# A change to a kernel

A Trainium2 kernel in Tile. Each change is traced through the code before it is run; then its result is given, and at the end why.

## The inputs

From the reference program:

~~~python
D_MODEL = 1024
BATCH = 1
SEQ = 256
DEPTH = 2
DEC_BATCH = 1
DEC_SEQ = 1024
PAST_LEN = 512
GRID_W = 64
N_REC = (DEPTH + 1) // 2
N_ATT = DEPTH // 2
POOL_WIDTH = D_MODEL // 2
POOL_WINDOWS = (2, 4, 8, 16)
POOL_GROUPS = len(POOL_WINDOWS)
POOL_GROUP_DIM = POOL_WIDTH // POOL_GROUPS
REC_WIDTH = D_MODEL // 2
REC_HEAD_DIM = 128
REC_HEADS = REC_WIDTH // REC_HEAD_DIM
CHUNK = 16
REC_IN_WIDTH = 2 * POOL_WIDTH + 5 * REC_WIDTH
REC_OUT_IN = POOL_WIDTH + REC_WIDTH
ATT_HEAD_DIM = 128
ATT_HEADS = D_MODEL // ATT_HEAD_DIM
ATT_KV_HEADS = 2
ATT_WIDTH = ATT_HEADS * ATT_HEAD_DIM
KV_WIDTH = ATT_KV_HEADS * ATT_HEAD_DIM
ATT_IN_WIDTH = 2 * ATT_WIDTH + 2 * KV_WIDTH
AXIS_DIM = ATT_HEAD_DIM // 2
Q_BLOCK = 128
ROPE_THETA = 10000.0
EPS = 1e-6
F_MIN = 1e-6
kernel_name = "hybrid_pool_hgrn2_gqa_prefix_diffusion_step"
_drawn_inputs = setup_inputs
def setup_inputs(seed: int = 0) -> dict:
    key = jax.random.key(seed)
    ks = jax.random.split(key, 21)
    f32 = jnp.float32
    def nrm(k, shape, scale):
        return jax.random.normal(k, shape, f32) * scale
    D = D_MODEL
    return {
        "x_prompt": nrm(ks[0], (BATCH, SEQ, D), 1.0),
        "x_sample": nrm(ks[1], (DEC_BATCH, DEC_SEQ, D), 1.0),
        "c": nrm(ks[2], (DEC_BATCH, D), 1.0),
        "state_hgrn": nrm(ks[3], (DEC_BATCH, N_REC, 2, REC_HEADS, REC_HEAD_DIM, REC_HEAD_DIM), 0.5),
        "cache_k": nrm(ks[4], (DEC_BATCH, N_ATT, PAST_LEN, ATT_KV_HEADS, ATT_HEAD_DIM), 1.0),
        "cache_v": nrm(ks[5], (DEC_BATCH, N_ATT, PAST_LEN, ATT_KV_HEADS, ATT_HEAD_DIM), 1.0),
        "c_ctx": nrm(ks[6], (D,), 1.0),
        "ada_w": nrm(ks[7], (DEPTH, D, 3 * D), 0.5 * D ** -0.5),
        "ada_b": nrm(ks[8], (DEPTH, 3 * D), 0.02),
        "norm_pre": 1.0 + nrm(ks[9], (DEPTH, D), 0.05),
        "norm_post": 1.0 + nrm(ks[10], (DEPTH, D), 0.05),
        "rec_w_in": nrm(ks[11], (N_REC, D, REC_IN_WIDTH), D ** -0.5),
        "rec_lb_logits": nrm(ks[12], (N_REC, 2, REC_WIDTH), 0.1),
        "rec_head_norm": 1.0 + nrm(ks[13], (N_REC, REC_HEAD_DIM), 0.05),
        "pool_w": nrm(ks[14], (N_REC, POOL_GROUPS, POOL_GROUP_DIM, POOL_GROUP_DIM), POOL_GROUP_DIM ** -0.5),
        "pool_scale": 1.0 + nrm(ks[15], (N_REC, POOL_WIDTH), 0.05),
        "rec_w_out": nrm(ks[16], (N_REC, REC_OUT_IN, D), REC_OUT_IN ** -0.5),
        "att_w_in": nrm(ks[17], (N_ATT, D, ATT_IN_WIDTH), D ** -0.5),
        "att_q_norm": 1.0 + nrm(ks[18], (N_ATT, ATT_HEAD_DIM), 0.05),
        "att_k_norm": 1.0 + nrm(ks[19], (N_ATT, ATT_HEAD_DIM), 0.05),
        "att_w_out": nrm(ks[20], (N_ATT, ATT_WIDTH, D), ATT_WIDTH ** -0.5),
    }
def setup_inputs(seed=0):
    import zlib
    import numpy as np
    out = dict(_drawn_inputs(seed))
    spreads = {}
    factors = {'state_hgrn': 8.0,
     'norm_post': 2.858,
     'rec_head_norm': 4.735,
     'pool_scale': 5.469,
     'att_q_norm': 8.0}
    for name, (base, spread) in spreads.items():
        noise = np.random.default_rng([zlib.crc32(name.encode()), seed]).standard_normal(out[name].shape)
        drawn = base * np.exp(spread * noise) if base else spread * noise
        out[name] = __import__('jax').numpy.asarray(drawn.astype(out[name].dtype))
    for name, factor in factors.items():
        out[name] = (out[name] * factor).astype(out[name].dtype)
    return out
~~~

## The kernel

This version passes the check below. Parts that the changes do not touch are left out, as marked.

~~~python
from contextlib import ExitStack
import concourse.bass as bass
import concourse.tile as tile
from concourse import mybir
from concourse._compat import with_exitstack
F32 = mybir.dt.float32
F32R = mybir.dt.float32r
I32 = mybir.dt.int32
U8 = mybir.dt.uint8
AF = mybir.ActivationFunctionType
ALU = mybir.AluOpType
AX = mybir.AxisListType
PSUM = bass.MemoryType.PSUM
DRAM = bass.MemoryType.DRAM
P = 128
D = 1024
KC = D // P
LAT = 1024
CTX = 256
TILES = ((0, 512), (512, 512), (1024, 256))
EPS = 1e-6
F_MIN = 1e-6
WINDOWS = (2, 4, 8, 16)
HEADS = 4
LEVELS = (1, 2, 4, 8, 16, 32, 64)
QHEADS = 8
HD = 128
PAST = 512
SCALE = HD ** -0.5
WPRI = 3000
VSPLIT = 7
VLEFT = 1
XC_STEP = 4
X0_STEP = 7
# ... lines 35 to 41 stand in the diff
G_ORDER = (((0,), range(8)), ((2,), range(4)), ((2, 1), range(4, 8)), ((1,), range(4)))
MID_PB = 5
MID_P0 = 5
MID_A2 = 6
MID_PRI = 300
FPRI2 = 2000
POST_US = 3.2
POST_PC = (5.0, 5.0, 2.0)
FIN_ORDER = (((0,), range(8)), ((1, 2), range(2)), ((1,), range(2, 8)), ((2,), range(2, 8)))
# ... lines 51 to 57 stand in the diff
LOAD_AHEAD = 6
GATE_STEP = 2.6
GATE_US = 8.0
WIN_US = 14.0
SPLIT_AHEAD = 3
RSQRT_SEED = float(0x5F3759DF)
@with_exitstack
def kernel_body(
    ctx: ExitStack,
    tc: tile.TileContext,
    xT, cT, ada, ada_b, npre, npost, w0, lb, hnorm, pool_w, pool_s, w0o,
    w1q, w1g, w1o, qn, kn, ck, cv, st, ident_d, masks_d, rope_c, rope_s, edge_d,
    yT, nst, nk, nv,
):
    nc = tc.nc
    V, A, G, T = nc.vector, nc.scalar, nc.gpsimd, nc.tensor
    dma = nc.sync.dma_start
    cp = ctx.enter_context(tc.tile_pool(name="cp", bufs=1))
    dp = ctx.enter_context(tc.tile_pool(name="dp", bufs=1, space=DRAM))
    def const(name, src, shape):
        t = cp.tile(shape, F32, tag=name, name=name)
        dma(t, src)
        return t
    c_raw = const("c_raw", cT, [P, KC, 2])
    ident = const("ident", ident_d, [P, P])
    adab = const("adab", ada_b, [P, 2, 24])
    pre = const("pre", npre, [P, 2, KC])
    lbt = const("lbt", lb, [P, 8])
    late_consts = []
    def later(name, src, shape):
        t = cp.tile(shape, F32, tag=name, name=name)
        late_consts.append((t, src))
        return t
    post = later("post", npost, [P, 2, KC])
    hn = later("hn", hnorm, [P, 1])
    ps_t = later("ps_t", pool_s, [P, 4])
    inv_d = cp.tile([P, 1], F32, tag="inv_d", name="inv_d")
    V.memset(inv_d, 1.0 / D)
# ... lines 96 to 117 left out
    cat_d = [
        [[dp.tile([P, n], F32, tag=f"cat{l}_{k}_{i}", name=f"cat{l}_{k}_{i}") for i, (_, n) in enumerate(TILES)]
         for k in range(KC)] for l in range(2)
    ]
    x1_d = [[dp.tile([P, n], F32, tag=f"x1_{k}_{i}", name=f"x1_{k}_{i}") for i, (_, n) in enumerate(TILES)] for k in range(KC)]
    g_d = [[dp.tile([P, n], F32, tag=f"g_{k}_{i}", name=f"g_{k}_{i}") for i, (_, n) in enumerate(TILES)] for k in range(KC)]
    q_d = [[dp.tile([P, n], F32, tag=f"q_{k}_{i}", name=f"q_{k}_{i}") for i, (_, n) in enumerate(TILES)] for k in range(KC)]
    small = ctx.enter_context(tc.tile_pool(name="small", bufs=3))
    def rsqrt_cols(src, n, scale):
        v = small.tile([P, 16], F32, tag="rs_v", name="rs_v")[:, :n]
        V.tensor_scalar(v, src, scale, EPS, op0=ALU.mult, op1=ALU.add)
# ... lines 129 to 131 left out
        for _ in range(3):
# ... lines 133 to 213 left out
    def prenorm_apply(l, i, xs, pb, hh, hl, tp, ks=range(KC)):
        n = TILES[i][1]
        s = seq_of(i)
        for k in ks:
            t = tp.tile([P, 512], F32, tag="ht", name="ht")[:, :n]
            V.scalar_tensor_tensor(t, xs[k], a_pre[l][:, k, s : s + 1], pb[:, :n], op0=ALU.mult, op1=ALU.mult)
            A.activation(hh[k], t, AF.Identity, bias=mod[l][:, k, s : s + 1])
            V.scalar_tensor_tensor(hl[k], t, mod[l][:, k, s : s + 1], hh[k].bitcast(F32), op0=ALU.add, op1=ALU.subtract)
    def alloc_h(pool, l, lazy=False):
        def high_slot(i, k, dtype=F32R):
            return pool.tile([P, TILES[i][1]], dtype, tag=f"hh{i}_{k}", name=f"hh{l}_{i}_{k}")
        hh = [[None if lazy else high_slot(i, k) for k in range(KC)] for i in range(len(TILES))]
        hl = [[None] * KC for _ in TILES]
        def low_slot(i, k, dtype):
            return pool.tile([P, TILES[i][1]], dtype, tag=f"hl{i}_{k}", name=f"hl{l}_{i}_{k}")
        return hh, hl, low_slot, high_slot
    wp = ctx.enter_context(tc.tile_pool(name="wp", bufs=1))
    def raw_w(src, name="w_raw"):
        raw = wp.tile([P, 512], F32, tag="wr", name=name, bufs=3)
        dma(raw, src)
# ... lines 234 to 244 left out
    hp0_cm = tc.tile_pool(name="hp0", bufs=1)
    hp0 = hp0_cm.__enter__()
    hh, hl, low0, _ = alloc_h(hp0, 0)
    class Issue:
# ... lines 249 to 256 left out
        def run(self):
            while self.tasks or self.fills:
                best = None
                for t in self.tasks:
                    ok = t[0]() if callable(t[0]) else t[0] <= self.clock
                    if ok and (best is None or t[1] < best[1]):
                        best = t
                if best is not None:
                    r = next(best[2], None)
                    if r is None:
                        self.tasks.remove(best)
                    else:
                        best[0] = r if callable(r) else self.clock + r
                    continue
                r = "end"
                while self.fills and r == "end":
                    r = next(self.fills[0], "end")
                    if r == "end":
                        self.fills.pop(0)
                if r == "end" or r == "blocked":
                    later = [t[0] for t in self.tasks if not callable(t[0]) and t[0] > self.clock]
                    if later:
                        self.clock = min(later)
                    elif self.tasks or self.fills:
                        assert r == "end" and not self.tasks, "no task can go on"
    def mm(out, lhsT, rhs, start, stop):
        T.matmul(out, lhsT, rhs, start=start, stop=stop)
        n = 1
        for x in out.shape[1:]:
            n *= x
        iss.spend(max(n, 256) / 2370.0 if lhsT.dtype == F32R else max(n, 128) / 600.0)
    def transpose(out, src):
        T.transpose(out, src, ident)
        iss.spend(0.11)
    def load_half(w, src, half, pri=WPRI, **kw):
        with tc.high_priority(offset=pri):
            raw = raw_w(src[:, half * 512 : (half + 1) * 512])
            hi, lo = split_w(raw, **kw)
        w[0].extend(hi[:, k * P : (k + 1) * P] for k in range(4))
        w[1].extend(lo[:, k * P : (k + 1) * P] for k in range(4))
    def load_w(src, pri=WPRI, **kw):
        w = [], []
# ... lines 299 to 307 stand in the diff
            mm(ps, w[1][k], rh[k], False, k == KC - 1)
            if k < KC - 1:
                yield 0
        done(ps)
        yield 0
    def chunk_fills(chunks, load, first=None):
        w = first[0] if first else load(chunks[0][0])
        for j, (src, cond, tiles) in enumerate(chunks):
            while not cond():
                yield "blocked"
            nxt = load(chunks[j + 1][0]) if j + 1 < len(chunks) else None
            for make in tiles:
                yield from make(w)
            w = nxt
    iss = Issue()
    ch, cl = [[[None] * KC for _ in TILES] for _ in range(2)]
    def cat_split(i, k, raw, lo_eng):
        n = TILES[i][1]
        ch[i][k] = hp0.tile([P, n], F32R, tag=f"hh{i}_{k}", name=f"ch{i}_{k}")
        cl[i][k] = hp0.tile([P, n], F32R, tag=f"hl{i}_{k}", name=f"cl{i}_{k}")
        A.copy(ch[i][k], raw)
        lo_eng.tensor_tensor(cl[i][k], raw, ch[i][k].bitcast(F32), op=ALU.subtract)
    cat_raw, w_mid = [], []
# ... lines 331 to 339 stand in the diff
        masks = rp.tile([P, 7, P], U8, tag="masks", name="masks")
        ORDER = (1, 0, 2)
        seen = set()
        def has(*keys):
            return lambda: all(k in seen for k in keys)
        def r1(tag, i):
            return rp.tile([P, TILES[i][1]], F32, tag=f"{tag}_{i}", name=f"{tag}_{i}")
        def r2(tag, i):
            return rp.tile([P, 2, TILES[i][1]], F32, tag=f"{tag}_{i}", name=f"{tag}_{i}")
        def silu_evac(ps, out):
            A.activation(out, ps, AF.Sigmoid)
            V.tensor_tensor(out, ps, out, op=ALU.mult)
        def halves(ap, h):
            v = ap.rearrange("p (b two h) -> p b two h", two=2, h=h)
            return v[:, :, 0, :], v[:, :, 1, :]
        def cut(t, off, ln, lev):
            x = t[:, 0, off : off + ln]
            gap = t.ap[1][0]
            return bass.AP(x.tensor, x.offset, [list(x.ap[0]), [2 * lev, ln // (2 * lev)], [lev + gap, 2], [1, lev]])
        Q, F, VT, GT, GP, U, GOT = {}, {}, {}, {}, {}, {}, {}
        def levels(h, i):
            n = TILES[i][1]
            nch = n // P
            yield has(("f", h, 1, i), ("out", h - 1, i)) if h else has(("f", h, 1, i))
            q, f = Q[i], F[i]
            k2 = r2("K2", i)
            for d in range(2):
                G.tensor_scalar(k2[:, d, :], f[:, d, :], -1.0, 1.0, op0=ALU.mult, op1=ALU.add)
            kd = r1("KC", i)
            G.tensor_tensor(kd, k2[:, 0, :], k2[:, 1, :], op=ALU.add)
            q2 = r2("Q2", i)
            V.tensor_tensor(q2[:, 0, :], q, f[:, 1, :], op=ALU.mult)
            V.tensor_tensor(q2[:, 1, :], q, f[:, 0, :], op=ALU.mult)
            am = r1("A", i)
            yield KD_US if h else KD0_US
            pl = lv.tile([P, 512], F32, tag="lv", name="lv_d")[:, :n]
            for c in range(nch):
                s = slice(c * P, (c + 1) * P)
                mm(pl[:, s], kd[:, s], q[:, s], True, True)
            A.copy(am, pl)
            tt, off = f, 0
            def kcopy(lev):
                kc = r1("KC", i)
# ... lines 383 to 389 stand in the diff
                    s = slice(c * P, (c + 1) * P)
                    mm(pl[:, s].rearrange("p (b two h) -> p b two h", two=2, h=lev), kc[:, s],
                       cut(q2, c * P, P, lev), True, True)
                nb = n // (2 * lev)
                gap = tt.ap[1][0]
                x = cut(k2, 0, n, lev)
                t0 = tt[:, 0, 1:2]
                tk = bass.AP(t0.tensor, t0.offset, [list(t0.ap[0]), [2, nb], [gap - 1, 2], [0, lev]])
                V.tensor_tensor(x, x, tk, op=ALU.mult)
                if lev < 64:
                    kc = kcopy(2 * lev)
                shp = [P, nb, lev]
                x = halves(q2[:, 1, :], lev)[1]
                V.tensor_tensor(x, x, halves(tt[:, 0, :], 1)[0].to_broadcast(shp), op=ALU.mult)
                x = halves(q2[:, 0, :], lev)[0]
                V.tensor_tensor(x, x, halves(tt[:, 1, :], 1)[1].to_broadcast(shp), op=ALU.mult)
                if lev == 1:
                    t2 = q.rearrange("p (d b) -> p d b", d=2)
                elif lev < 64:
                    t2 = f[:, :, off : off + nb]
                    off += nb
                else:
                    t2 = small.tile([P, 2, 4], F32, tag="tot", name="tot", bufs=6)[:, :, :nb]
                v = tt.rearrange("p d (b two) -> p d b two", two=2)
                V.tensor_tensor(t2, v[:, :, :, 0], v[:, :, :, 1], op=ALU.mult)
                tt = t2
                am_, pl_ = [t_.rearrange("p (c t) -> p c t", t=P) for t_ in (am, pl)]
                if lev >= 32:
                    for r in range(0, P, lev):
                        c0 = r ^ lev
                        A.copy(am_[r : r + lev, :, c0 : c0 + lev], pl_[r : r + lev, :, c0 : c0 + lev])
                else:
                    V.copy_predicated(am_, masks[:, li, :].unsqueeze(1).to_broadcast([P, nch, P]), pl_)
                if lev < 64:
                    yield LEV_US
            GOT[h, i] = (k2, q2, am, tt)
            seen.add(("got", h, i))
        def vtrans(h, i):
# ... lines 428 to 430 left out
            pt = ms.tile([P, 512], F32, tag="ms", name="vtp")[:, :n]
# ... lines 432 to 434 left out
            seen.add(("v", h, i))
        def s_tile(tag):
            return rp.tile([P, P], F32, tag=tag, name=tag, bufs=6 if tag == "SF" else 9)
        def step(s_prev, a_col, u, tag):
            s_new = s_tile(tag)
            with tc.high_priority(offset=FPRI):
                if s_prev is None:
# ... lines 442 to 445 left out
        def out(h, i, sf, sb):
            n = TILES[i][1]
            nch = n // P
            _, q2, am, _ = GOT[h, i]
            yield has(("g", h, i))
            yield lambda: len([x for x in seen if x[0] == "sq"]) < 2
            v, g = VT[i], GT[i]
            seen.add(("sq", h, i))
            po = ms.tile([P, 512], F32, tag="ms", name="po")[:, :n]
            for c in range(nch):
                s = slice(c * P, (c + 1) * P)
                ops = [(v[:, s], am[:, s])]
                if sf[c] is not None:
                    ops.append((sf[c], q2[:, 1, s]))
                if sb[c] is not None:
# ... lines 461 to 467 left out
            seen.add(("out", h, i))
# ... lines 469 to 472 left out
            seen.discard(("sq", h, i))
# ... lines 474 to 476 left out
            pb = ms.tile([P, 512], F32, tag="ms", name="pb")[:, :n]
# ... lines 478 to 482 left out
            seen.add(("g_used", h, i))
        def finish(h):
            sf = [None] * 10
            sb = [None] * 10
            if h:
                yield has(*[("out", h - 1, i) for i in range(3)])
# ... lines 489 to 492 left out
            def update(i, d):
# ... lines 494 to 496 left out
                pt = ms.tile([P, 512], F32, tag="ms", name="kt_p")[:, :n]
# ... lines 498 to 504 left out
                pu = ms.tile([P, 512], F32, tag="ms", name="u_p")[:, :n]
# ... lines 506 to 521 left out
            yield has(("got", h, 1), ("v", h, 1))
            yield FIN_US
            back(1, (yield from update(1, 1)))
            uf1 = rp.tile([P, 512], F32, tag="UF", name="UF")
            A.copy(uf1, (yield from update(1, 0)))
            yield has(("got", h, 0), ("v", h, 0))
            back(0, (yield from update(0, 1)))
            fwd(0, (yield from update(0, 0)))
            yield 1.0
            iss.spawn(1, out(h, 0, sf[0:4], sb[0:4]))
            yield has(("out", h, 0))
# ... lines 533 to 535 left out
            yield has(("got", h, 2), ("v", h, 2))
            tot = GOT[h, 2][3]
            uf = yield from update(2, 0)
            sf[9] = step(None, None, uf[:, 0:P], "SF")
            fin_f = step(sf[9], tot[:, 0, 1:2], uf[:, P : 2 * P], "SF")
            ub = yield from update(2, 1)
# ... lines 542 to 551 left out
        def pool_tail(g):
            w = WINDOWS[g]
            hw = w // 2
            yield has(*[("u", g, i) for i in range(3)])
            u = U[0]
            E_ = G if g else V
            for i in (0, 1, 2):
                n = TILES[i][1]
                src, st_, tog = u[:, pos[i] - hw : pos[i] + n + hw - 1], 1, 0
                span = n + w - 1
                while st_ < w:
                    span -= st_
                    b = rp.tile([P, 528], F32, tag=f"pb{tog}", name=f"pb{tog}")[:, :span]
                    E_.tensor_tensor(b, src[:, :span], src[:, st_ : st_ + span], op=ALU.add)
                    src, st_, tog = b, st_ * 2, 1 - tog
                if i != 1:
                    E_.tensor_tensor(src[:, 0:hw], src[:, 0:hw], edge[:, g, 0:hw], op=ALU.mult)
                if i != 0 and hw > 1:
                    e = src[:, n - hw + 1 : n]
                    E_.tensor_tensor(e, e, edge[:, g, 8 : 8 + hw - 1], op=ALU.mult)
                if g:
                    yield WIN_US
                d = rp.tile([P, 528], F32, tag=f"pb{tog}", name="pd")[:, :n]
                V.scalar_tensor_tensor(
                    d, src[:, :n], 1.0 / w, u[:, pos[i] : pos[i] + n], op0=ALU.mult, op1=ALU.subtract)
                if i == 2:
                    seen.add(("u_used", g))
                yield PT_US
                yield has(("gp", g, i))
                pp = ms.tile([P, 512], F32, tag="ms", name="pp")[:, :n]
                mm(pp, pw_t[:, g, :], d, True, True)
                V.scalar_tensor_tensor(GP[i], pp, ps_t[:, g : g + 1], GP[i], op0=ALU.mult, op1=ALU.mult)
                dma(cat_d[0][g][i], GP[i])
                if g == 0 and i == 0:
                    dma(cat_raw[0], cat_d[0][0][0])
                    cat_split(0, 0, cat_raw[0], G)
                seen.add(("gp_used", g, i))
        MENG = V
        AENG = {mybir.EngineType.PE}
        def modulations():
            for l, jb in ((0, 4), (0, 5), (1, 2), (1, 0), (1, 3), (1, 1)):
                acc = [rp.tile([P, 512], F32, tag=f"macc{s}", name=f"macc{s}") for s in range(2)]
                for k in range(KC):
                    raw = ada_tile(l, jb, k, rp, "ada", 2)
                    for s in range(2):
                        if k == 0:
                            MENG.tensor_scalar(acc[s], raw, sil_c[:, k, s : s + 1], None, op0=ALU.mult)
                        else:
                            MENG.scalar_tensor_tensor(
                                acc[s], raw, sil_c[:, k, s : s + 1], acc[s], op0=ALU.mult, op1=ALU.add)
                    yield MOD_US
                pm = sm.tile([P, 16], F32, tag="sm", name="pm")[:, :8].rearrange("p (j s) -> p j s", s=2)
                for j in range(4):
                    for s in range(2):
                        mm(pm[:, j, s : s + 1], acc[s][:, j * P : (j + 1) * P], one_c, True, True)
                mod_bias(l, jb, pm)
                yield 0.0
# ... lines 609 to 623 stand in the diff
                    F[i] = r2("F", i)
                f = F[i][:, d, :]
                A.activation(f, ps, AF.Sigmoid)
# ... lines 627 to 641 stand in the diff
                silu_evac(ps, GT[i])
                seen.add(("g", h, i))
            cond = has(*[("g_used", h - 1, i) for i in range(3)]) if h else has()
            return w0[24 + h], cond, [pf(24 + h, i, lambda ps, i=i: done(i, ps)) for i in (0, 1, 2)]
        GROUPS = (3, 2, 1, 0)
        def c_u(g):
            def done(i, ps):
                if i == 0:
                    U[0] = rp.tile([P, UW], F32, tag="pu", name="pu")
                    for lo, hi in ((0, 8), (LOFF + LAT, COFF), (COFF + CTX, UW)):
                        G.memset(U[0][:, lo:hi], 0.0)
                A.copy(U[0][:, pos[i] : pos[i] + TILES[i][1]], ps)
                seen.add(("u", g, i))
            cond = has(("u_used", g + 1)) if g < 3 else has()
            return w0[g], cond, [pf(g, i, lambda ps, i=i: done(i, ps)) for i in (0, 1, 2)]
        def c_gp(g):
            def done(i, ps):
                GP[i] = r1("GP", i)
                silu_evac(ps, GP[i])
                seen.add(("gp", g, i))
                if g == 0 and i == 0:
                    raws = [t[:, j, :] for t in [r2(tag, 0) for tag in ("K2", "Q2", "F")] for j in range(2)]
                    raws += [r1(tag, 0) for tag in ("A", "V")]
                    for k in range(1, KC):
                        dma(raws[k], cat_d[0][k][0])
                        cat_split(0, k, raws[k], G)
                    cat_raw.append(raws[0])
# ... lines 669 to 675 stand in the diff
            (("Q", 0), ("KC", 0), ("KC", 1), ("pu", 2), ("F", 1), ("UF", 1)),
        )
        def ada_load(jb, half):
            raws = []
            for tag, i in SLOT_TAGS[half]:
                if tag in ("K2", "Q2", "F"):
                    t = r2(tag, i)
                    raws += [t[:, 0, :], t[:, 1, :]]
                elif tag in ("pu", "UF"):
                    t = rp.tile([P, i * 512], F32, tag=tag, name=tag)
                    raws += [t[:, x * 512 : (x + 1) * 512] for x in range(i)]
                else:
                    raws.append(r1(tag, i))
            for k in range(KC):
                dma(raws[k], ada[0, k * P : (k + 1) * P, jb * 512 : (jb + 1) * 512])
            return raws
        X = {}
        def x_of(i, k):
            return X[i, k]
        def x_load(i):
            o, n = TILES[i]
            for k in range(KC):
                X[i, k] = low0(i, k, F32)
                dma(X[i, k], xT[:, k, o : o + n])
        def x_squares(i, acc, eng):
            n = TILES[i][1]
            for k in range(KC):
                if k == 0:
                    A.activation(acc, x_of(i, k), AF.Square)
                else:
                    sq = rp.tile([P, 512], F32, tag="sq", name="sq", bufs=2)[:, :n]
                    A.activation(sq, x_of(i, k), AF.Square)
                    eng.tensor_tensor(acc, acc, sq, op=ALU.add)
        def x_cols(i, acc):
            nch = TILES[i][1] // P
            pc = sm.tile([P, 16], F32, tag="sm", name="pc")[:, :nch]
            for c in range(nch):
                mm(pc[:, c : c + 1], acc[:, c * P : (c + 1) * P], inv_d, True, True)
            return rsqrt_cols(pc, nch, 1.0)
        def x_rows(i, y):
            n = TILES[i][1]
            pb = ms.tile([P, 512], F32, tag="ms", name="pb")[:, :n]
# ... lines 718 to 720 left out
        def x_apply(i, pb, ks):
            n = TILES[i][1]
            s = seq_of(i)
            def low(k, t):
                hl[i][k] = low0(i, k, F32R)
                V.scalar_tensor_tensor(
                    hl[i][k], t, mod[0][:, k, s : s + 1], hh[i][k].bitcast(F32), op0=ALU.add, op1=ALU.subtract)
            held = None
            for k in ks:
                t = rp.tile([P, 512], F32, tag="kt", name="ht", bufs=2)[:, :n]
                V.scalar_tensor_tensor(t, x_of(i, k), a_pre[0][:, k, s : s + 1], pb, op0=ALU.mult, op1=ALU.mult)
                A.activation(hh[i][k], t, AF.Identity, bias=mod[0][:, k, s : s + 1])
                if held:
                    low(*held)
                held = (k, t)
            low(*held)
        def mod_rows(jb, raws, pause, ks=range(KC), sums=None):
            pr = lv.tile([P, 512], F32, tag="lv", name="mod_row")[:2]
            for k in ks:
                mm(pr, sil_c[:, k, :], raws[k], k == ks[0], k == ks[-1])
                yield pause
            row = r1("GP", 0)[:2]
            A.copy(row, pr)
            yield 1.0
            pm = sm.tile([P, 16], F32, tag="sm", name="pm")[:, :8].rearrange("p (j s) -> p j s", s=2)
            for j in range(4):
                c = slice(j * P, (j + 1) * P)
                if sums is None:
                    mm(pm[:, j, :], row[:, c], ident[:2, :2], True, True)
                    continue
                for s in range(2):
                    mm(pm[:, j, s : s + 1], row[:, c], ident[:2, s : s + 1], True, False)
                    mm(pm[:, j, s : s + 1], sums[s][:, c], one_c, False, True)
            mod_bias(0, jb, pm)
        def mod_sums(raws, acc, ks):
            for k in ks:
                for s in range(2):
                    if k == ks[0]:
                        V.tensor_scalar(acc[s], raws[k], sil_c[:, k, s : s + 1], None, op0=ALU.mult)
                    else:
                        V.scalar_tensor_tensor(
                            acc[s], raws[k], sil_c[:, k, s : s + 1], acc[s], op0=ALU.mult, op1=ALU.add)
        def small_loads():
            dma(pw_t, pool_w)
            dma(edge, edge_d)
            for t, src in late_consts:
                dma(t, src)
            for li in range(7):
# ... lines 769 to 775 stand in the diff
            r2_ = ada_load(2, 0)
            x_load(1)
            r0_ = ada_load(0, 1)
            acc = rp.tile([P, 512], F32, tag="macc0", name="xacc")
            x_squares(1, acc, V)
            yield from mod_rows(2, r2_, 0.0)
            mod_pre(0, 0)
            lower_bounds()
            for j in range(3):
                load_part(j, 0)
            r3_ = ada_load(3, 0)
            r1_ = ada_load(1, 2)
            load_part(0, 1)
            load_part(1, 1)
            x_load(0)
            x_load(2)
            rows = mod_rows(0, r0_, 0.0)
            for _ in range(XC_STEP):
                yield next(rows)
            y = x_cols(1, acc)
            yield from rows
            pb = x_rows(1, y)
            x_apply(1, pb, range(4))
            yield from mod_rows(3, r3_, 0.0)
            mod_pre(0, 1)
            seen.add("h1a")
            acc0 = rp.tile([P, 512], F32, tag="macc1", name="xacc")
            x_squares(0, acc0, V)
            acc2 = rp.tile([P, 512], F32, tag="macc0", name="xacc")[:, :CTX]
            x_squares(2, acc2, V)
            small_loads()
            yield 1.0
            rows = mod_rows(1, r1_, 0.5)
            for _ in range(X0_STEP):
                yield next(rows)
            ys = [x_cols(0, acc0), x_cols(2, acc2)]
            yield from rows
            x_apply(1, pb, range(4, 8))
            yield 2.0
            seen.add(("h", 1))
            for i, y in zip((0, 2), ys):
                x_apply(i, x_rows(i, y), range(KC))
                yield 2.0
                seen.add(("h", i))
        first = []
        def opening_fill():
            while "h1a" not in seen:
                yield "blocked"
            gens = [make(w) for make, w, _ in parts]
            for j in range(3):
                for _ in range(4):
# ... lines 827 to 830 left out
            while ("h", 1) not in seen:
                yield "blocked"
            for j in range(3):
                yield from gens[j]
# ... lines 835 to 837 left out
        chunks = [c_v(0, (1,)), c_q(0, rest), c_f(0, 0, rest), c_f(0, 1, rest), c_v(0, rest)]
        for h in range(HEADS):
            g = 3 - h
            if h:
                chunks += [c_q(h), c_f(h, 0), c_f(h, 1), c_v(h)]
            chunks += [c_u(g), c_gp(g), c_g(h)] if h < 3 else [c_g(h), c_u(g), c_gp(g)]
            for j, i in enumerate(ORDER):
# ... lines 845 to 850 left out
        iss.fills.append(chunk_fills(chunks, lambda src: load_w(src, act_hi=True), first))
# ... lines 852 to 855 left out
    hp_cm = tc.tile_pool(name="hp1", bufs=1, side="right", reuse_waits="tile")
# ... lines 857 to 859 left out
    def mid_phase(es):
        ent = es.enter_context
        rp = ent(tc.tile_pool(name="rm", bufs=1, reuse_waits="tile"))
        pj = ent(tc.tile_pool(name="m_pj", bufs=4, space=PSUM, reuse_waits="tile"))
        bc = ent(tc.tile_pool(name="m_bc", bufs=2, space=PSUM, reuse_waits="tile"))
        sm = ent(tc.tile_pool(name="m_sm", bufs=1, space=PSUM, reuse_waits="tile"))
        seen = set()
        def has(*keys):
            return lambda: all(k in seen for k in keys)
# ... lines 869 to 892 left out
        def stats(src, n):
            nch = n // P
            pc = sm.tile([P, 16], F32, tag="sm", name="pc")[:, :nch]
            for c in range(nch):
                mm(pc[:, c : c + 1], src[:, c * P : (c + 1) * P], inv_d, True, True)
# ... lines 898 to 904 left out
        def post_chain(i):
# ... lines 906 to 908 left out
            pb = yield from stats(acc[i], n)
# ... lines 910 to 924 left out
            pb = yield from stats(a2, n)
# ... lines 926 to 935 left out
            seen.add(("h", i))
# ... lines 937 to 942 left out
        def po(o, i):
            return lambda w: proj_fill(pj, f"po_{i}_{o}", i, w, ch[i], cl[i], lambda ps: out_done(o, i, ps))
        def pg(o, i):
            return lambda w: proj_fill(pj, f"pg_{i}_{o}", i, w, hh1[i], hl1[i], lambda ps: g_done(o, i, ps))
# ... lines 947 to 949 left out
        for tiles, os in OUT_ORDER:
            chunks += [(w0o[o], has(), [po(o, i) for i in tiles]) for o in os]
        for tiles, os in G_ORDER:
            cond = has(*[("h", i) for i in tiles])
            chunks += [(w1g[o], cond, [pg(o, i) for i in tiles]) for o in os]
        iss.fills.append(chunk_fills(chunks, lambda src: load_w(src, act_hi=True), w_mid))
# ... lines 956 to 959 left out
    kvp = tc.tile_pool(name="kv", bufs=1, reuse_waits="tile")
# ... lines 961 to 973 left out
    def load_block(col):
        whs, wls = [], []
        for kk in range(KC // 2):
            with tc.high_priority(offset=WPRI):
                raw = raw_w(w1q[col, :, kk * 512 : (kk + 1) * 512])
# ... lines 979 to 982 left out
    def tok_steps(ps, i, c, w, ks=range(KC)):
# ... lines 984 to 996 left out
    def phase_b(es):
        ent = es.enter_context
        rp = ent(tc.tile_pool(name="rb", bufs=2, reuse_waits="tile"))
        pj = ent(tc.tile_pool(name="b_pj", bufs=5, space=PSUM, reuse_waits="tile"))
        tr = ent(tc.tile_pool(name="b_tr", bufs=3, space=PSUM, reuse_waits="tile"))
        seen = set()
        def has(*keys):
            return lambda: all(k in seen for k in keys)
# ... lines 1005 to 1013 left out
        def t256(tag, bufs=2):
# ... lines 1015 to 1084 left out
        def block(b):
            def make(i):
                def gen(w):
                    nch = TILES[i][1] // P
                    zs = []
                    ss = small.tile([P, 8], F32, tag="ss", name="ss")[:, : 2 * nch]
                    new = lambda c: pj.tile([P, 512], F32, tag="pj", name=f"tok_{b}_{i}_{c}")[:, :256]
                    begun = [new(c) for c in range(nch)] if i == 1 else []
                    for ks in (range(4), range(4, 6)) if begun else ():
                        for c in range(nch):
                            yield from tok_steps(begun[c], i, c, w, ks)
                    for c in range(nch):
                        ps = begun[c] if begun else new(c)
                        yield from tok_steps(ps, i, c, w, range(6 if begun else 0, KC))
                        z = t256("zr", 8)
                        A.copy(z, ps)
                        sq = t256("sq", 3)
                        A.activation(sq, ps, AF.Square)
                        V.tensor_reduce(
                            ss[:, 2 * c : 2 * c + 2], sq.rearrange("p (h d) -> p h d", d=HD), axis=AX.X, op=ALU.add)
                        zs.append(z)
                        yield 0
                    iss.spawn(b, normed(b, i, zs, ss))
                return gen
            return b, has(), [make(i) for i in (2, 0, 1)]
        def vgen(i, c):
            def gen(w):
                ps = pj.tile([P, 512], F32, tag="pj", name=f"v_{i}_{c}")[:, :256]
                yield from tok_steps(ps, i, c, w)
# ... lines 1114 to 1118 left out
        chunks = [block(b) for b in range(5)] + [(5, has(), [vgen(i, c) for i, c in vwork[:VSPLIT]])]
# ... lines 1120 to 1125 left out
    def phase_c(es):
        ent = es.enter_context
        rp = ent(tc.tile_pool(name="rc", bufs=2, reuse_waits="tile"))
        ss = ent(tc.tile_pool(name="c_s", bufs=4, space=PSUM, reuse_waits="tile"))
        pt_p = ent(tc.tile_pool(name="c_pt", bufs=2, space=PSUM, reuse_waits="tile"))
        po_p = ent(tc.tile_pool(name="c_po", bufs=2, space=PSUM, reuse_waits="tile"))
# ... lines 1132 to 1157 left out
        def unit_setup(hd, parts):
            rows = parts[-1][4] + 1
            u = dict(hd=hd, parts=parts, rows=rows, sps=[])
# ... lines 1161 to 1163 left out
        def score_part(u, x):
            hd = u["hd"]
            qc, gi, ko, kn_, row = u["parts"][x]
# ... lines 1167 to 1177 left out
        def expo_bias(u):
            u["nm"] = u["mx"]
            if u["rows"] == 1:
                u["nm"] = small.tile([P, 1], F32, tag="nm", name="nm")
                V.tensor_reduce(u["nm"], u["mx"][:, : len(u["parts"])], axis=AX.X, op=ALU.max, negate=True)
        def expo_part(u, x):
            qc, gi, ko, kn_, row = u["parts"][x]
# ... lines 1185 to 1187 left out
        def transpose_part(u, x):
            hd = u["hd"]
            if "pth" not in hd:
                if not late:
                    hp_cm.__exit__(None, None, None)
                    rt_cm = tc.tile_pool(name="rt", bufs=2, side="right", reuse_waits="tile")
# ... lines 1194 to 1201 left out
            qc, gi, ko, kn_, row = u["parts"][x]
# ... lines 1203 to 1221 left out
        def low_part(u):
            if u["lo"] is not None:
                u["lo"]()
                u["lo"] = None
        def totals(hd):
# ... lines 1227 to 1240 left out
            rd = dp.tile([n], F32, tag=f"rd{hd['h']}_{hd['i']}", name=f"rd{hd['h']}_{hd['i']}")
# ... lines 1242 to 1253 left out
        def values(hd):
            n, groups = hd["n"], hd["groups"]
            kcs = [(gi, b) for gi, (_, kn_) in enumerate(groups) for b in range(kn_ // P)]
# ... lines 1257 to 1279 left out
        def v_items(i, c):
            def steps():
                ps = po_p.tile([P, 512], F32, tag="po", name=f"v_{i}_{c}")[:, :256]
                yield from tok_steps(ps, i, c, vw)
# ... lines 1284 to 1292 left out
        for j in range(len(work) + 1):
            cur = None
            if j < len(work):
                i, h, x = work[j]
                for i2, h2, _ in work[j : j + LOAD_AHEAD]:
                    if (i2, h2) not in heads:
                        heads[(i2, h2)] = head_setup(i2, h2)
                for i2, h2, _ in work[j : j + SPLIT_AHEAD]:
# ... lines 1301 to 1303 left out
            nt = len(prev["parts"]) if prev else 0
            ns = len(cur["parts"]) if cur else 0
# ... lines 1306 to 1319 left out
            while gated:
                gate_out(gated.pop())
            if prev:
                hd = prev["hd"]
                if (prev["parts"][-1][0] + 1) * P == hd["n"]:
# ... lines 1325 to 1331 left out
        while gated:
# ... lines 1333 to 1341 left out
    def wide(i):
        quad = lambda tag, dt: late[0].tile([P, 4, 512], dt, tag=tag, name=f"{tag}_{i}")
# ... lines 1344 to 1356 left out
    def fin_phase(es):
        ent = es.enter_context
        rp = ent(tc.tile_pool(name="rf", bufs=1, reuse_waits="tile"))
        pj = ent(tc.tile_pool(name="f_pj", bufs=4, space=PSUM, reuse_waits="tile"))
        bc = ent(tc.tile_pool(name="f_bc", bufs=2, space=PSUM, reuse_waits="tile"))
        sm = ent(tc.tile_pool(name="f_sm", bufs=1, space=PSUM, reuse_waits="tile"))
# ... lines 1363 to 1365 left out
        seen = set()
# ... lines 1367 to 1372 left out
        def later_tiles():
# ... lines 1374 to 1377 left out
            for k in range(KC):
                n = TILES[2][1]
                raw = rp.tile([P, n], F32, tag="craw", name="craw", bufs=3)
                hi, lo = [rp.tile([P, n], F32R, tag=f"{t}2_{k}", name=f"{t}2_{k}") for t in ("ch", "cl")]
# ... lines 1382 to 1386 left out
        def gates():
# ... lines 1388 to 1410 left out
            seen.add("gate")
        def post_chain(i):
# ... lines 1413 to 1422 left out
            yield lambda: "gate" in seen
# ... lines 1424 to 1439 left out
        def done(o, i, ps):
            n = TILES[i][1]
            if i < 2:
                y = quads[i][o // 4][:, o % 4, :]
            else:
                y = y2[o // 2][:, o % 2, :]
            ys[i, o] = y
            with tc.high_priority(offset=FPRI2):
                sq = ring("sq", n, 3) if o else ring("acc", n, 2)
                acc.setdefault(i, sq)
                A.activation(sq, ps, AF.Square)
                A.copy(y, ps)
            if o:
                (V if i == 2 else G).tensor_tensor(acc[i], acc[i], sq, op=ALU.add)
            if o == KC - 1:
                iss.spawn(i, post_chain(i))
        def loader(key):
            if w_first:
                return w_first.pop()
            return load_w(w1o[key[0]], act_hi=True, lo_eng=V if key[1] == (2,) else G)
        def po(o, i):
            return lambda w: proj_fill(pj, f"po_{i}_{o}", i, w, fh[i], fl[i], lambda ps: done(o, i, ps))
# ... lines 1462 to 1469 left out
_INS = ["xT", "cT", "ada", "ada_b", "npre", "npost", "w0", "lb", "hnorm", "pool_w", "pool_s", "w0o",
        "w1q", "w1g", "w1o", "qn", "kn", "ck", "cv", "st", "ident", "masks", "rope_c", "rope_s", "edge"]
_OUTS = [("yT", (P, KC, LAT + CTX)), ("nst", (2, HEADS, P, P)), ("nk", (CTX, 256)), ("nv", (CTX, 256))]
def _constants():
# ... lines 1474 to 1483 left out
    col = (t % 64).astype(np.float32)
    inv = np.float32(10000.0) ** (-np.arange(0, 64, 2, dtype=np.float32) / np.float32(64))
    inv = inv.astype(np.float32)
    ang = np.concatenate([row[:, None] * inv[None, :], col[:, None] * inv[None, :]], axis=-1)
# ... lines 1488 to 1499 left out
def _layout(i):
# ... lines 1501 to 1505 left out
    out = {
# ... lines 1507 to 1512 left out
        "w0": cols(f["rec_w_in"][0]),
# ... lines 1514 to 1529 left out
def kernel(**inputs):
    import numpy as np
    import concourse.bacc as bacc
    from concourse.bass_utils import run_bass_kernel_spmd
# ... lines 1534 to 1536 left out
    for name in _INS:
        a = data[name]
        arrays[f"in_{name}"] = a
        args.append(nc.dram_tensor(f"in_{name}", a.shape, mybir.dt.from_np(a.dtype), kind="ExternalInput").ap())
    for name, shape in _OUTS:
        args.append(nc.dram_tensor(f"out_{name}", shape, F32, kind="ExternalOutput").ap())
# ... lines 1543 to 1552 left out
~~~

## The check

Each version is built for the chip and then run in the instruction-level simulator with its race detector on. The run must end, and the outputs must be finite and agree with the reference within bounds. A version can fail by a data race, a semaphore race, a deadlock, NaN or inf, wrong values, a read of memory that it has not written, or a refusal by the build. The simulator fills memory that was never written with NaN and refuses most reads of bytes that still belong to an earlier tile. Tile gives a tile its slot at its first write; tiles of one tag take their slots in the order in which the code first writes them, while other ready work may be reordered; a deadlock over slots is found when the kernel is built. The race detector takes semaphore waits and drains, with what follows from them, as order. Queue order serves between TensorE's matmuls and transposes, except in the row-tile case below; on another engine it does not order a compute instruction's write after an earlier compute instruction's read, whatever the distance. It also counts as data races, when nothing orders them, two engines on one PSUM bank and 32-partition quadrant, reads included; two matmuls from different row tiles of one tiling mode into one bank and quadrant; and two Pool instructions in which different Q7 cores both read or both write the same 16 partitions, the cores being counted from each operand's start partition. A wait on an engine's compute instruction covers its earlier compute instructions. Most reads of SBUF or PSUM bytes last written under another tensor's name are refused, padding included.

## Change 1, to the kernel above

~~~diff
--- before.py
+++ after.py
@@ -35,7 +35,7 @@
 PT_US = 6.5
 KT_US = 1.2
 PB_US = 4
-FIN_US = 2
+FIN_US = 3.2
 VT_US = 1.5
 PC_US = 2.5
 OUT_ORDER = (((0,), range(8)), ((2, 1), range(4)), ((2,), range(4, 8)), ((1,), range(4, 8)))
@@ -51,7 +51,8 @@
 WXB = 10
 FPRI = 300
 KD0_US = 18
-KD_US = 5
+KD_US = 6.5
+L1_US = 2.4
 ROPE_US = 14
 LEV_US = 7
 MOD_US = 6
@@ -299,9 +300,9 @@
         for half in range(2):
             load_half(w, src, half, pri, **kw)
         return w
-    def proj_fill(pool, name, i, w, rh, rl, done):
+    def proj_fill(pool, name, i, w, rh, rl, done, tag="pj"):
         n = TILES[i][1]
-        ps = pool.tile([P, 512], F32, tag="pj", name=name)[:, :n]
+        ps = pool.tile([P, 512], F32, tag=tag, name=name)[:, :n]
         for k in range(KC):
             mm(ps, w[0][k], rh[k], k == 0, False)
             mm(ps, w[0][k], rl[k], False, False)
@@ -331,9 +332,9 @@
     def phase_a(es):
         ent = es.enter_context
         rp = ent(tc.tile_pool(name="ra", bufs=1, reuse_waits="tile"))
-        pj = ent(tc.tile_pool(name="a_pj", bufs=3, space=PSUM, reuse_waits="tile"))
+        pj = ent(tc.tile_pool(name="a_pj", bufs=2, space=PSUM, reuse_waits="tile"))
         lv = ent(tc.tile_pool(name="a_lv", bufs=2, space=PSUM, reuse_waits="tile"))
-        ms = ent(tc.tile_pool(name="a_ms", bufs=2, space=PSUM, reuse_waits="tile"))
+        ms = ent(tc.tile_pool(name="a_ms", bufs=3, space=PSUM, reuse_waits="tile"))
         sm = ent(tc.tile_pool(name="a_sm", bufs=1, space=PSUM, reuse_waits="tile"))
         pw_t = rp.tile([P, 4, P], F32, tag="pw", name="pw_t")
         edge = rp.tile([P, 4, 16], F32, tag="edge", name="edge")
@@ -383,7 +384,7 @@
                 A.copy(kc.rearrange("p (b two h) -> p b two h", two=2, h=lev), cut(k2, 0, n, lev))
                 return kc
             kc = kcopy(1)
-            yield 1.0
+            yield L1_US
             for li, lev in enumerate(LEVELS):
                 pl = lv.tile([P, 512], F32, tag="lv", name=f"lv_{lev}")[:, :n]
                 for c in range(nch):
@@ -609,15 +610,21 @@
             mod_post(0)
             mod_pre(1, 0)
             mod_pre(1, 1)
-        def pf(oc, i, done):
-            return lambda w: proj_fill(pj, f"pj_{oc}_{i}", i, w, hh[i], hl[i], done)
+        def pf(oc, i, done, key=None, spare=False):
+            def make(w):
+                while key is not None and key not in seen:
+                    yield "blocked"
+                yield from proj_fill(ms if spare else pj, f"pj_{oc}_{i}", i, w, hh[i], hl[i], done, "ms" if spare else "pj")
+            return make
+        def after(kind, h, i):
+            return (kind, h - 1, i) if h else None
         def c_q(h, tiles=ORDER):
             def done(i, ps):
                 Q[i] = r1("Q", i)
                 silu_evac(ps, Q[i])
-            cond = has(*[("got", h - 1, i) for i in range(3)]) if h else has(*[("h", i) for i in tiles])
-            return w0[8 + h], cond, [pf(8 + h, i, lambda ps, i=i: done(i, ps)) for i in tiles]
-        def c_f(h, d, tiles=ORDER):
+            cond = has() if h else has(*[("h", i) for i in tiles])
+            return w0[8 + h], cond, [pf(8 + h, i, lambda ps, i=i: done(i, ps), after("got", h, i)) for i in tiles]
+        def c_f(h, d, tiles=ORDER, spare=False):
             col = d * 4 + h
             def done(i, ps):
                 if d == 0:
@@ -627,15 +634,16 @@
                 A.activation(f, f, AF.Identity, bias=lo_b[:, col : col + 1], scale=one_lo[:, col : col + 1])
                 G.tensor_scalar(f, f, F_MIN, 1.0, op0=ALU.max, op1=ALU.min)
                 seen.add(("f", h, d, i))
-            cond = has(*[("got", h - 1, i) for i in range(3)]) if h else has(*[("h", i) for i in tiles])
-            return w0[12 + col], cond, [pf(12 + col, i, lambda ps, i=i: done(i, ps)) for i in tiles]
+            cond = has() if h else has(*[("h", i) for i in tiles])
+            return w0[12 + col], cond, [
+                pf(12 + col, i, lambda ps, i=i: done(i, ps), after("got", h, i), spare) for i in tiles]
         def c_v(h, tiles=ORDER):
             def done(i, ps):
                 VT[i] = r1("V", i)
                 A.copy(VT[i], ps)
                 iss.spawn(2, vtrans(h, i))
-            cond = has(*[("out", h - 1, i) for i in range(3)]) if h else has(*[("h", i) for i in tiles])
-            return w0[20 + h], cond, [pf(20 + h, i, lambda ps, i=i: done(i, ps)) for i in tiles]
+            cond = has() if h else has(*[("h", i) for i in tiles])
+            return w0[20 + h], cond, [pf(20 + h, i, lambda ps, i=i: done(i, ps), after("out", h, i)) for i in tiles]
         def c_g(h):
             def done(i, ps):
                 GT[i] = r1("G", i)
@@ -669,7 +677,8 @@
                 if g == 0 and i == 1:
                     w_mid.append(load_w(w0o[0], act_hi=True))
             cond = has(*[("gp_used", g + 1, i) for i in range(3)]) if g < 3 else has()
-            return w0[4 + g], cond, [pf(4 + g, i, lambda ps, i=i: done(i, ps)) for i in (0, 1, 2)]
+            return w0[4 + g], cond, [
+                pf(4 + g, i, lambda ps, i=i: done(i, ps), None if g or i else ("g_used", 3, 0)) for i in (0, 1, 2)]
         SLOT_TAGS = (
             (("K2", 0), ("Q2", 0), ("F", 0), ("K2", 1)),
             (("Q2", 1), ("A", 0), ("A", 1), ("V", 0), ("V", 1), ("G", 0), ("G", 1)),
@@ -769,7 +778,7 @@
                 mf = rp.tile([P, 512], F32, tag="GP_1", name="mf")[:, :P]
                 dma(mf, masks_d[:, li, :])
                 G.tensor_scalar(masks[:, li, :], mf, 1.0, 0.0, op0=ALU.mult, op1=ALU.add)
-        parts = [(make, ([], []), src) for src, _, (make,) in (c_q(0, (1,)), c_f(0, 0, (1,)), c_f(0, 1, (1,)))]
+        parts = [(make, ([], []), src) for src, _, (make,) in (c_q(0, (1,)), c_f(0, 0, (1,)), c_f(0, 1, (1,), True))]
         def load_part(j, half):
             load_half(parts[j][1], parts[j][2], half, 0, act_hi=True)
         def opening():
~~~

### Trace

1. Hunks in order.
- Constants: FIN_US 2 to 3.2, KD_US 5 to 6.5, new L1_US 2.4. These feed the `Issue` clock only.
- `proj_fill`: PSUM tag becomes a parameter, default "pj".
- `phase_a` pools: `a_pj` 3 to 2, `a_ms` 2 to 3, with `a_lv` 2 and `a_sm` 1.
- `levels`: `yield 1.0` becomes `yield L1_US`.
- `pf`: optional key that blocks one tile, optional `spare` sending it to pool `ms`, tag "ms". New helper `after`.
- `c_q`, `c_f`, `c_v`: for h > 0 the chunk condition is empty and each tile waits on `("got", h-1, i)` or `("out", h-1, i)`. Touches tags Q_i, F_i, V_i.
- `c_gp`: for g == 0, i == 0 the tile waits on `("g_used", 3, 0)`.
- `parts`: the third opening projection is `c_f(0, 1, (1,), True)`.

2. PSUM space. Each [P, 512] F32 tile is 2 KiB, one bank; [P, 16] pads to one. The sum is 2 + 2 + 3 + 1 = 8 banks, as before (3 + 2 + 2 + 1). It fits exactly.

3. Opening with two `pj` slots. `gens = [make(w) for make, w, _ in parts]`, then three generators are each advanced 4 times, leaving three accumulations open. Would the third need a missing slot? parts[0] is pj_8_1 and parts[1] is pj_12_1, both in `pj`. parts[2] has h = 0, d = 1, so col = 4 and the tile is pj_16_1 in `ms`. Two `pj` tiles are open against two slots, so this closes.

4. Number of `next` calls. `make` is now itself a generator. For h = 0, `after` returns None, so the `while` yields nothing, and `yield from proj_fill` gives its first value after k = 0 as before. Four advances still end after k = 3, for which half 0 of the weights (4 blocks) is loaded. The unpack `(make,)` still sees a list of one.

5. `ms` during the opening. Tiles in code order: `pb` of `x_rows(1, y)`, then pj_16_1 after "h1a", then `x_rows(0)` and `x_rows(2)` after `seen.add(("h", 1))`. `pb` is last read by `x_apply(1, pb, range(4, 8))`, written before `("h", 1)`. With three slots: pb, pj_16_1, rows 0; rows 2 takes the slot of pb, whose readers are already in the code. Does a fifth `ms` tile come before pj_16_1 is evacuated? `vtrans(0, 1)` is spawned by `c_v(0, (1,))`, which is in `chunks`, after the printed `yield from gens[j]`. `mod_rows` uses `lv` and `sm`. pj_16_1 is read by the sigmoid in `c_f`'s `done`. No old tile is read behind a fourth later one, on the printed lines.

6. Later `pj` use. Fills run one at a time from `self.fills[0]`, and `chunk_fills` finishes one tile before the next, so one `pj` tile is open at a time. Two slots are enough.

7. Q_i across heads. `done` in `c_q` takes `r1("Q", i)` (one slot) and rebinds `Q[i]`. The old tile is read in `levels(h-1, i)` as `q`, in the lev 1 matmuls, and as `t2` at lev 1, so as `tt` at lev 2. All stand before `seen.add(("got", h, i))`. The key is got of the same tile. Trip h = 1: tile 1 waits on got(0,1), tile 0 on got(0,0), tile 2 on got(0,2). Could `levels(0, i)` fetch a rebound `Q[i]`? It fetches before it sets got. This closes for h = 2 and 3 too.

8. F_i across heads. `c_f(h, 0)` follows the whole of `c_q(h)`, whose last tile needed got(h-1, 2). By then all three gots are set, so the per-tile keys of `c_f` are already true and F_i is as protected as before. `GOT[...]` keeps k2, q2, am and `tot`; the last is a `small` tile, not a view of F.

9. V_i across heads. This is a real loosening: V_1 is rewritten after out(h-1, 1), while `finish(h-1)` may still be on tile 2. Does that task read V_1 again? Its printed order is update(1,1), update(1,0), update(0,1), update(0,0), out(h, 0), then `yield has(("out", h, 0))`. Lines 533 to 535 are left out, after which come the updates of tile 2. The product for the forward pass of tile 1 is kept in `uf1`, so update(1, ·) is over before any out. `out` binds `VT[i]` before `seen.add(("out", h, i))`, and the operand list of its matmuls, with `v[:, s]`, is printed before it. Tiles 0 and 2 are alike. No visible later read of V_i exists.

10. `ms` pressure from the earlier `vtrans(h, 1)`. It may fall between `out` and `update` steps of the previous head. Whether a `vtp`, `po` or `kt_p` tile is held over a yield lies in omitted lines. The printed `sq` gate allows two outs at once, and the pool rose from 2 to 3. A residual risk stays, small.

11. Can a fill block for ever? A blocked fill with no timed task trips `"no task can go on"`. got(h-1, i) needs f(h-1, 1, i) and out(h-2, i); out(h-1, i) needs g(h-1, i), v and got of head h-1, plus the S chain. Chunks of head h-1, `c_g` included, all stand before `c_q(h)`. For `("g_used", 3, 0)`: at h = 3 the list is `[c_g(h), c_u(g), c_gp(g)]`, so g(3, ·) is projected first. `out(3, 0)` needs no gp key. `pool_tail(0)` waits on gp but nothing on the way to out(3, 0) is printed as waiting on it. No cycle.

12. The reuse in `c_gp` at g = 0, i = 0. It rebinds K2_0, Q2_0, F_0, A_0 and V_0 and loads `cat_d[0][k][0]` for k = 1 to 7. The new key makes `out(3, 0)` go past its reads of `am`, `q2` and `v` first. K2_0 is read in `update(0, ·)`, before that out is spawned. Rows for g = 1 to 3 follow from `gp_used`, set after their `dma`. The hh0_k slots have their last readers in this very projection, issued before `done`. The key tightens an order, and closes.

13. Weights. With empty conditions, `nxt = load(...)` is issued earlier, but still after all matmuls of chunk j-1 and before those of chunk j. At most the current and next weights are live, as before, and each slot's former readers are earlier in the code. No slot cycle.

14. Races. Semaphores are generated from the tracked accesses. pj_16_1 has its own bank, its matmuls use K = 128, and its evacuation depends on the last one. `first` flags (`k == 0`) clear only that bank, which the Trainium skill's PSUM page names as the zero region. The three open accumulations sit in three banks, so none clears another's bits.

15. Weighing. No certain fault was found. The riskiest new access is the write of V_i under the per-tile out key, closed by `seen.add(("out", h, i))` after the matmuls on `v`. Next is the spare accumulation in `ms`, closed by the count in step 5. What remains is a slot deadlock through hidden holds of `ms` tiles. The forecast is that the version passes.

Verdict before the run: it passes the check (chance of passing: 86 in 100).

### Result

The version passed the check. It also gave the right result on a Trainium2 chip.

## Why change 1 passed

A near version produced NaN or inf:

~~~text
NonfiniteError: cat0_7_0_111 has 65536 nan elements, 100%
~~~

From that version to this one:

~~~diff
--- before.py
+++ after.py
@@ -678,5 +678,6 @@
                     w_mid.append(load_w(w0o[0], act_hi=True))
             cond = has(*[("gp_used", g + 1, i) for i in range(3)]) if g < 3 else has()
-            return w0[4 + g], cond, [pf(4 + g, i, lambda ps, i=i: done(i, ps)) for i in (0, 1, 2)]
+            return w0[4 + g], cond, [
+                pf(4 + g, i, lambda ps, i=i: done(i, ps), None if g or i else ("g_used", 3, 0)) for i in (0, 1, 2)]
         SLOT_TAGS = (
             (("K2", 0), ("Q2", 0), ("F", 0), ("K2", 1)),
~~~

The weak place is the last pool projection. In `c_gp`, with `g == 0 and i == 0`, `done` issues `dma(raws[k], cat_d[0][k][0])` for k = 1 to 7. Rows 1 to 3 come from `pool_tail`, and `gp_used` covers them. Rows 4 to 7 are the recurrent heads' outputs, so row 7 belongs to head 3, the last one. Its store must stand in the code before the load, because Tile derives a dependency from accesses already traced.

In the near version nothing in the condition ties this fill to `out(3, 0)`. Its message names `cat0_7_0_111` with 65536 NaN elements: 128 × 512, the whole of layer 0, row 7, tile 0. That is a load traced before the store. The only differing lines add the key `("g_used", 3, 0)`, and `pf` yields "blocked" until it is in `seen`. `out` adds that key as its last printed act; the store itself is in left-out lines, likely just before it.

The kernel before the change has no such key either. What kept the order there was likely only the `Issue` clock, with FIN_US 2, KD_US 5 and `yield 1.0`. Here those pauses grow and chunk conditions loosen, so fills can run ahead. The rule comes from the code and the message.

Elsewhere the per-tile keys hold: `Q[i]` is last used before `seen.add(("got", h, i))`, and three accumulations open in two `pj` slots and one `ms` slot.

The trace in hindsight. The forecast was right, but the real risk was only partly closed. Step 12 judged the decisive line. It credits the key with ordering `out(3, 0)`'s reads of `am`, `q2` and `v`, and checks rows "for g = 1 to 3", yet loads run to k = 7 and the head rows 4 to 7 go unexamined. Step 15 is false in "The riskiest new access is the write of V_i": by the near run it is the load of `cat_d[0][7][0]`, held by `("g_used", 3, 0)`. Step 7 misplaces one read: the lev 1 matmuls take `kc` and `q2`, while `q` is read by the two products that make `q2` and by the `kd` matmuls before the loop; its conclusion stands, since these too come before `seen.add(("got", h, i))`. The bank sum 2 + 2 + 3 + 1 = 8 and col 4 giving pj_16_1 recount correctly. Steps 9 and 10 leaned on left-out lines; the pass settles their doubts about V_i and about `ms` slots for the simulator's run, and the chip's right result agrees.

To carry over. When a change alters the pauses or conditions that decide the order in which code is traced, check for each load of a DRAM tile that something other than the `Issue` clock, such as an explicit key, puts its store earlier in the code; include every row of the load loop, the last head's too.
